# Reordering the stages of the per-expert software pipeline in the MoE main loop (routing, gather, transposes, down-projection, output accumulation)

A Trainium2 kernel in Tile, reviewed for correctness before it was run.

## The reference

~~~python
import jax, jax.numpy as jnp
from jax import lax
import numpy as np
D_MODEL = 1024
BATCH = 1
SEQ = 512
DEPTH = 1
CHUNK = 64
D_MIX = D_MODEL
D_RNN = D_MIX // 2
RNN_BLOCKS = 8
RNN_BLOCK = D_RNN // RNN_BLOCKS
CONV_WIDTH = 4
RG_C = 8.0
N_HEADS = 8
HEAD_DIM = 64
D_ATTN = N_HEADS * HEAD_DIM
IDX_HEADS = 8
IDX_DIM = 64
TOPK_KEYS_MAX = 256
Q_BLOCK = 128
N_EXPERTS = 32
TOPK_EXPERTS = 4
D_FF = D_MODEL
SWIGLU_ALPHA = 1.702
SWIGLU_LIMIT = 7.0
MOE_BLOCK = 256
EPS = 1e-6
IN_SPLITS = [D_RNN, D_RNN, D_ATTN, D_ATTN, D_ATTN, IDX_HEADS * IDX_DIM, IDX_DIM, IDX_HEADS]
D_IN = sum(IN_SPLITS)
kernel_name = "hybrid_rglru_dsa_moe_adaln"
def rms_norm(x, g):
    xf = x.astype(jnp.float32)
    y = xf * lax.rsqrt(jnp.mean(xf * xf, axis=-1, keepdims=True) + EPS)
    return (y * g.astype(jnp.float32)).astype(x.dtype)
def rg_lru_branch(xr, xg, conv_w, conv_b, w_a, b_a, w_x, b_x, lam):
    B, S, _ = xr.shape
    xc = lax.conv_general_dilated(
        xr, conv_w[:, None, :].astype(xr.dtype), window_strides=(1,),
        padding=[(CONV_WIDTH - 1, 0)], dimension_numbers=("NWC", "WIO", "NWC"),
        feature_group_count=D_RNN) + conv_b
    xb = xc.reshape(B, S, RNN_BLOCKS, RNN_BLOCK)
    r = jax.nn.sigmoid((jnp.einsum("bshi,hij->bshj", xb, w_a).reshape(B, S, D_RNN) + b_a).astype(jnp.float32))
    i = jax.nn.sigmoid((jnp.einsum("bshi,hij->bshj", xb, w_x).reshape(B, S, D_RNN) + b_x).astype(jnp.float32))
    log_a = -RG_C * r * jax.nn.softplus(-lam.astype(jnp.float32))
    a = jnp.exp(log_a)
    mult = jnp.sqrt(-jnp.expm1(2.0 * log_a))
    u = mult * i * xc.astype(jnp.float32)
    def combine(left, right):
        a1, b1 = left
        a2, b2 = right
        return a1 * a2, a2 * b1 + b2
    _, h = lax.associative_scan(combine, (a, u), axis=1)
    return (jax.nn.gelu(xg.astype(jnp.float32)) * h).astype(xr.dtype)
def dsa_attention(q, k, v, q_idx, k_idx, w_idx):
    B, S = q.shape[0], q.shape[1]
    n_sel = min(TOPK_KEYS_MAX, S // 4)
    n_qb = S // Q_BLOCK
    key_chunk = jnp.arange(S) // CHUNK
    k_idx_f = k_idx.astype(jnp.float32)
    gather = jax.vmap(lambda t, idx: t[idx])
    def to_blocks(t):
        return jnp.swapaxes(t.reshape((B, n_qb, Q_BLOCK) + t.shape[2:]), 0, 1)
    def one_block(args):
        qb, qib, wb, bi = args
        q_chunk = (bi * Q_BLOCK + jnp.arange(Q_BLOCK)) // CHUNK
        s = jnp.einsum("bqhd,bsd->bqhs", qib.astype(jnp.float32), k_idx_f) * (IDX_DIM ** -0.5)
        score = jnp.einsum("bqh,bqhs->bqs", wb.astype(jnp.float32) * (IDX_HEADS ** -0.5), jax.nn.relu(s))
        admissible = key_chunk[None, :] <= q_chunk[:, None]
        score = jnp.where(admissible[None], score, -jnp.inf)
        _, sel = lax.top_k(score, n_sel)
        valid = (sel // CHUNK) <= q_chunk[None, :, None]
        ks = gather(k, sel)
        vs = gather(v, sel)
        logits = jnp.einsum("bqhd,bqkhd->bqhk", qb, ks).astype(jnp.float32) * (HEAD_DIM ** -0.5)
        logits = jnp.where(valid[:, :, None, :], logits, -jnp.inf)
        p = jax.nn.softmax(logits, axis=-1).astype(v.dtype)
        return jnp.einsum("bqhk,bqkhd->bqhd", p, vs)
    out = lax.map(one_block, (to_blocks(q), to_blocks(q_idx), to_blocks(w_idx), jnp.arange(n_qb)))
    return jnp.swapaxes(out, 0, 1).reshape(B, S, D_ATTN)
def moe_ffn(h, w_router, b_router, w1, b1, w2, b2):
    T, D = h.shape
    logits = (h @ w_router + b_router).astype(jnp.float32)
    top_val, top_e = lax.top_k(logits, TOPK_EXPERTS)
    gates = jax.nn.softmax(top_val, axis=-1).astype(h.dtype)
    TK = T * TOPK_EXPERTS
    e_flat = top_e.reshape(TK)
    tok_flat = jnp.arange(TK, dtype=jnp.int32) // TOPK_EXPERTS
    order = jnp.argsort(e_flat, stable=True)
    e_sorted = e_flat[order]
    counts = jnp.bincount(e_flat, length=N_EXPERTS)
    group_start = jnp.cumsum(counts) - counts
    padded = (counts + MOE_BLOCK - 1) // MOE_BLOCK * MOE_BLOCK
    pad_end = jnp.cumsum(padded)
    pad_start = pad_end - padded
    dest = pad_start[e_sorted] + jnp.arange(TK, dtype=jnp.int32) - group_start[e_sorted]
    n_rows = TK + N_EXPERTS * MOE_BLOCK
    n_blocks = n_rows // MOE_BLOCK
    row_tok = jnp.full((n_rows,), T, jnp.int32).at[dest].set(tok_flat[order])
    row_gate = jnp.zeros((n_rows,), h.dtype).at[dest].set(gates.reshape(TK)[order])
    block_e = jnp.minimum(jnp.searchsorted(pad_end, jnp.arange(n_blocks, dtype=jnp.int32) * MOE_BLOCK, side="right"), N_EXPERTS - 1)
    h_pad = jnp.concatenate([h, jnp.zeros((1, D), h.dtype)], axis=0)
    def expert_block(args):
        tok, gate, e = args
        u = h_pad[tok] @ w1[e] + b1[e]
        u_glu = jnp.minimum(u[:, ::2], SWIGLU_LIMIT)
        u_lin = jnp.clip(u[:, 1::2], -SWIGLU_LIMIT, SWIGLU_LIMIT)
        act = u_glu * jax.nn.sigmoid(SWIGLU_ALPHA * u_glu) * (u_lin + 1)
        return (act @ w2[e] + b2[e]) * gate[:, None]
    y = lax.map(expert_block, (row_tok.reshape(n_blocks, MOE_BLOCK), row_gate.reshape(n_blocks, MOE_BLOCK), block_e))
    return jax.ops.segment_sum(y.reshape(n_rows, D), row_tok, num_segments=T + 1)[:T]
def hybrid_layer(x, c, w_ada, b_ada, norm1_g, w_in, conv_w, conv_b, w_rg_a, b_rg_a, w_rg_x, b_rg_x,
                 lru_lambda, q_norm_g, k_norm_g, kidx_norm_g, rg_out_g, attn_out_g, w_out, norm2_g,
                 w_router, b_router, w1, b1, w2, b2):
    B, S, D = x.shape
    mod = jax.nn.silu(c) @ w_ada + b_ada
    sh1, sc1, g1, sh2, sc2, g2 = jnp.split(mod[:, None, :], 6, axis=-1)
    h = rms_norm(x, norm1_g) * (1 + sc1) + sh1
    z = h @ w_in
    xr, xg, q, k, v, qi, ki, wi = jnp.split(z, [int(s) for s in np.cumsum(IN_SPLITS)[:-1]], axis=-1)
    y_rnn = rg_lru_branch(xr, xg, conv_w, conv_b, w_rg_a, b_rg_a, w_rg_x, b_rg_x, lru_lambda)
    q = rms_norm(q.reshape(B, S, N_HEADS, HEAD_DIM), q_norm_g)
    k = rms_norm(k.reshape(B, S, N_HEADS, HEAD_DIM), k_norm_g)
    v = v.reshape(B, S, N_HEADS, HEAD_DIM)
    qi = qi.reshape(B, S, IDX_HEADS, IDX_DIM)
    ki = rms_norm(ki, kidx_norm_g)
    y_attn = dsa_attention(q, k, v, qi, ki, wi)
    mix = jnp.concatenate([rms_norm(y_rnn, rg_out_g), rms_norm(y_attn, attn_out_g)], axis=-1) @ w_out
    x = x + g1 * mix
    h2 = rms_norm(x, norm2_g) * (1 + sc2) + sh2
    ff = moe_ffn(h2.reshape(B * S, D), w_router, b_router, w1, b1, w2, b2).reshape(B, S, D)
    return x + g2 * ff
def setup_inputs(seed: int = 0) -> dict:
    key = jax.random.key(seed)
    ks = jax.random.split(key, 26)
    f32 = jnp.float32
    L = DEPTH
    def nrm(k, shape, scale):
        return jax.random.normal(k, shape, f32) * scale
    a_c = jax.random.uniform(ks[12], (L, D_RNN), f32, 0.81, 0.998)
    sig = a_c ** (1.0 / RG_C)
    return {
        "x": nrm(ks[0], (BATCH, SEQ, D_MODEL), 1.0),
        "c": nrm(ks[1], (BATCH, D_MODEL), 1.0),
        "w_ada": nrm(ks[2], (L, D_MODEL, 6 * D_MODEL), 0.5 * D_MODEL ** -0.5),
        "b_ada": nrm(ks[3], (L, 6 * D_MODEL), 0.02),
        "norm1_g": 1.0 + nrm(ks[4], (L, D_MODEL), 0.02),
        "w_in": nrm(ks[5], (L, D_MODEL, D_IN), D_MODEL ** -0.5),
        "conv_w": nrm(ks[6], (L, CONV_WIDTH, D_RNN), CONV_WIDTH ** -0.5),
        "conv_b": nrm(ks[7], (L, D_RNN), 0.02),
        "w_rg_a": nrm(ks[8], (L, RNN_BLOCKS, RNN_BLOCK, RNN_BLOCK), RNN_BLOCK ** -0.5),
        "b_rg_a": nrm(ks[9], (L, D_RNN), 0.02),
        "w_rg_x": nrm(ks[10], (L, RNN_BLOCKS, RNN_BLOCK, RNN_BLOCK), RNN_BLOCK ** -0.5),
        "b_rg_x": nrm(ks[11], (L, D_RNN), 0.02),
        "lru_lambda": jnp.log(sig) - jnp.log1p(-sig),
        "q_norm_g": 1.0 + nrm(ks[13], (L, HEAD_DIM), 0.02),
        "k_norm_g": 1.0 + nrm(ks[14], (L, HEAD_DIM), 0.02),
        "kidx_norm_g": 1.0 + nrm(ks[15], (L, IDX_DIM), 0.02),
        "rg_out_g": 1.0 + nrm(ks[16], (L, D_RNN), 0.02),
        "attn_out_g": 1.0 + nrm(ks[17], (L, D_ATTN), 0.02),
        "w_out": nrm(ks[18], (L, D_MIX, D_MODEL), D_MIX ** -0.5),
        "norm2_g": 1.0 + nrm(ks[19], (L, D_MODEL), 0.02),
        "w_router": nrm(ks[20], (L, D_MODEL, N_EXPERTS), D_MODEL ** -0.5),
        "b_router": nrm(ks[21], (L, N_EXPERTS), 0.01),
        "w1": nrm(ks[22], (L, N_EXPERTS, D_MODEL, 2 * D_FF), D_MODEL ** -0.5),
        "b1": nrm(ks[23], (L, N_EXPERTS, 2 * D_FF), 0.02),
        "w2": nrm(ks[24], (L, N_EXPERTS, D_FF, D_MODEL), D_FF ** -0.5),
        "b2": nrm(ks[25], (L, N_EXPERTS, D_MODEL), 0.02),
    }
def reference(x, c, w_ada, b_ada, norm1_g, w_in, conv_w, conv_b, w_rg_a, b_rg_a, w_rg_x, b_rg_x,
              lru_lambda, q_norm_g, k_norm_g, kidx_norm_g, rg_out_g, attn_out_g, w_out, norm2_g,
              w_router, b_router, w1, b1, w2, b2):
    for l in range(DEPTH):
        x = hybrid_layer(x, c, w_ada[l], b_ada[l], norm1_g[l], w_in[l], conv_w[l], conv_b[l],
                         w_rg_a[l], b_rg_a[l], w_rg_x[l], b_rg_x[l], lru_lambda[l], q_norm_g[l],
                         k_norm_g[l], kidx_norm_g[l], rg_out_g[l], attn_out_g[l], w_out[l], norm2_g[l],
                         w_router[l], b_router[l], w1[l], b1[l], w2[l], b2[l])
    return x
_drawn_inputs = setup_inputs
def setup_inputs(seed=0):
    import zlib
    import numpy as np
    out = dict(_drawn_inputs(seed))
    spreads = {}
    factors = {'norm1_g': 3.487,
     'conv_b': 3.69,
     'b_rg_a': 8.0,
     'b_rg_x': 8.0,
     'q_norm_g': 8.0,
     'k_norm_g': 8.0,
     'kidx_norm_g': 4.812,
     'rg_out_g': 8.0,
     'attn_out_g': 8.0,
     'norm2_g': 3.954,
     'b_router': 7.618,
     'b1': 8.0,
     'b2': 43.744}
    for name, (base, spread) in spreads.items():
        noise = np.random.default_rng([zlib.crc32(name.encode()), seed]).standard_normal(out[name].shape)
        drawn = base * np.exp(spread * noise) if base else spread * noise
        out[name] = __import__('jax').numpy.asarray(drawn.astype(out[name].dtype))
    for name, factor in factors.items():
        out[name] = (out[name] * factor).astype(out[name].dtype)
    return out
~~~

## The kernel before

This version passed the check below.

Parts that the change does not touch are left out, as marked.

~~~python
from contextlib import ExitStack
from functools import partial
import concourse.bass as bass
import concourse.tile as tile
from concourse import mybir
from concourse._compat import with_exitstack
F32 = mybir.dt.float32
F32R = mybir.dt.float32r
BF = mybir.dt.bfloat16
I32 = mybir.dt.int32
AF = mybir.ActivationFunctionType
OP = mybir.AluOpType
AX = mybir.AxisListType
PSUM = bass.MemoryType.PSUM
DRAM = bass.MemoryType.DRAM
S, D, H, HD, E, FF = 512, 1024, 8, 64, 32, 1024
NT = S // 128
KD = D // 128
EPS = 1e-6
NEG = -1.0e30
GONE = -3.0e38
LIMIT = 7.0
GLU_MAX = 6.9999532
CAP = 128
ARENA = 191
SLOT = 16
MAGIC = float(0x5F1FFFF9)
# ... lines 28 to 30 left out
def layer(ctx, tc, x, c, w_ada, b_ada, norm1_g, w_in, conv_w, conv_b, w_rg_a, b_rg_a, w_rg_x, b_rg_x,
# ... lines 32 to 34 left out
    V, A, T, G = nc.vector, nc.scalar, nc.tensor, nc.gpsimd
# ... lines 36 to 39 left out
    const = ctx.enter_context(tc.tile_pool(name="const", bufs=1))
    dram = ctx.enter_context(tc.tile_pool(name="dram", bufs=1, space=DRAM))
    psp = ctx.enter_context(tc.tile_pool(name="psp", bufs=1, space=PSUM))
    base = (nc.sbuf_usable_end - ARENA * 1024) // 1024 * 1024
    views = {}
    h2_d = dram.tile([S, D], F32, name="h2_d")
    mod_d = dram.tile([4, D], F32, name="mod_d")
    out_rows = out[0]
    bk = [psp.tile([128, 512], F32, name=f"bank{i}") for i in range(8)]
# ... lines 49 to 52 left out
    def mem(kb, *shape, dt=F32):
# ... lines 54 to 57 left out
        if key not in views:
            assert kb * 1024 % 32 == 0 and kb * 1024 + n * (2 if dt == BF else 4) <= nc.sbuf_usable_end - base
            views[key] = nc.alloc_sbuf_tensor_at(f"mem{len(views)}", [128, n], dt, offset=base + int(kb * 1024)).ap()
        v = views[key]
# ... lines 62 to 71 left out
    R = [SLOT * i for i in range(7)]
# ... lines 73 to 99 left out
    ident = const.tile([128, 128], F32)
    V.tensor_scalar(ident, jp, 0.0, None, op0=OP.is_equal)
    later = const.tile([128, 128], BF)
    V.tensor_scalar(later, jp, 0.0, None, op0=OP.is_gt)
    onesb = const.tile([128, 128], BF)
    V.memset(onesb, 1.0)
    ones = const.tile([128, 32], F32)
    V.memset(ones, 1.0)
    slots = const.tile([128, 128], BF)
    G.iota(slots, pattern=[[1, 128]], base=0, channel_multiplier=0, allow_small_or_imprecise_dtypes=True)
    tok = const.tile([128, NT], F32)
    G.iota(tok, pattern=[[128, NT]], base=0, channel_multiplier=1, allow_small_or_imprecise_dtypes=True)
    fold = const.tile([128, E], F32)
# ... lines 113 to 115 left out
    g2r = const.tile([128, D], F32)
    def rstd_of(ss, n, name, t=None):
        if t is None:
            t = const.tile([128, 3, ss.shape[-1]], F32, name=name, tag=name, bufs=2)
# ... lines 120 to 138 left out
    cc = const.tile([128, KD], F32)
    nc.scalar.dma_start(cc, at(c, 0, [[KD, 128], [1, KD]]))
    bcols = const.tile([128, 3, KD], F32)
# ... lines 142 to 168 left out
    ss = const.tile([128, NT], F32)
# ... lines 170 to 185 left out
    cs = const.tile([128, KD], F32)
# ... lines 187 to 200 left out
    A1 = const.tile([128, KD], F32)
    B1 = const.tile([128, KD], F32)
# ... lines 203 to 206 left out
    for k in range(KD):
        h = mem(176.75 + 2 * (k % 4), S)
        (G if k % 2 else V).tensor_scalar(h, xT[k], A1[:, k:k + 1], B1[:, k:k + 1], op0=OP.mult, op1=OP.add)
        A.activation(hh[:, k, :], xT[k], AF.Identity, scale=A1[:, k:k + 1], bias=B1[:, k:k + 1])
        V.tensor_sub(hl[:, k, :], h, hh[:, k, :])
    svt = const.tile([128, 43], F32)
# ... lines 213 to 223 left out
    coef = const.tile([128, 4], F32)
    A.activation(coef, svt[:, 28:32], AF.Exp, scale=-1.0)
    A.activation(coef, coef, AF.Ln, bias=1.0)
    V.tensor_scalar(coef, coef, -4.0, None, op0=OP.mult)
    npiece = [0]
# ... lines 229 to 283 left out
    ssk = const.tile([128, NT], F32)
# ... lines 285 to 294 left out
    wis = const.tile([128, NT, H], F32)
# ... lines 296 to 313 left out
    m8s = [[const.tile([128, 8], F32, name=f"m8{i}{j}") for j in range(2)] for i in range(1, NT)]
# ... lines 315 to 330 left out
    def rg_in(b):
        u, m, a = rg_u[:, b], rg_m[:, b], xrp[:, b, 3:]
        A.activation(u, xrp[:, b, 0:S], AF.Identity, scale=cw(0, b), bias=cb(b))
        for j in range(1, 4):
            V.scalar_tensor_tensor(u, xrp[:, b, j:j + S], cw(j, b), u, op0=OP.mult, op1=OP.add)
        pr, pi = bank(4, 5), bank(4, 5)
        T.matmul(pr, bd[:, 0, b, :], u, start=True, stop=True)
        T.matmul(pi, bd[:, 1, b, :], u, start=True, stop=True)
        A.activation(m, pr, AF.Tanh, scale=0.5, bias=bra(b))
        A.activation(pi, pi, AF.Tanh, scale=0.5, bias=brx(b))
        V.scalar_tensor_tensor(u, pi, 1.0, u, op0=OP.add, op1=OP.mult)
        A.activation(a, m, AF.Exp, scale=coef[:, b:b + 1], bias=coef[:, b:b + 1])
        A.activation(m, m, AF.Tanh, scale=coef[:, b:b + 1], bias=coef[:, b:b + 1])
        A.activation(pr, a, AF.Square)
        V.scalar_tensor_tensor(m, pr, 1.0, m, op0=OP.add, op1=OP.mult)
# ... lines 346 to 387 left out
    brt = const.tile([128, E], F32)
    nc.scalar.dma_start(brt, at(b_router, 0, [[0, 128], [1, E]]))
    nc.scalar.dma_start(wrt, w_router[0].rearrange("(p k) e -> p k e", k=KD))
    b1q = const.tile([128, 512], F32)
# ... lines 392 to 399 left out
    def norm_heads(z, name, kb, tmp):
        sa = const.tile([128, NT * H], F32, name="sa" + name)
# ... lines 402 to 438 left out
    ssA = const.tile([128, NT], F32)
# ... lines 440 to 488 left out
    def attend(i):
# ... lines 490 to 492 left out
        sums = const.tile([128, 2, H], F32, name="sums", tag="sums", bufs=2)
        for h in range(H):
# ... lines 495 to 500 left out
            P, PT = Ps[natt[0] % 4], PTs[natt[0] % 4]
            low = const.tile([128, 1], F32, name="low", tag="low", bufs=4)
            V.tensor_tensor_reduce(P[:, :n], p[:, :n], mask[i], -float(HD ** -0.5), 3.0e38, OP.add, OP.min, low)
            A.activation(P[:, :n], P[:, :n], AF.Exp, scale=-1.0, bias=low, accum_out=sums[:, 0, h:h + 1])
            pp = bank(4, 5)
            for j in range(i + 1):
# ... lines 507 to 514 left out
    selb = const.tile([128, NT, E], BF)
    gts = const.tile([128, NT, E], F32)
    c0 = const.tile([128, E], F32)
    def router_weights():
        cols = const.tile([128, 2, KD], F32, name="cols2")
# ... lines 520 to 526 left out
    def mix_tile(i, wh, wl):
        y = yB[:, i]
        ssB = const.tile([128, 1], F32, name="ssB", tag="ssB", bufs=2)
# ... lines 530 to 543 left out
    def router_tile(i):
# ... lines 545 to 552 left out
        ss2 = const.tile([128, 1], F32, name="ss2", tag="ss2", bufs=2)
# ... lines 554 to 558 left out
        lg = const.tile([128, E], F32, name="lgr", tag="lgr", bufs=2)
# ... lines 560 to 562 left out
        m8 = const.tile([128, 12], F32, name="m8r", tag="m8r", bufs=2)
# ... lines 564 to 566 left out
        mr = const.tile([128, E], F32, name="mr", tag="mr", bufs=2)
        V.match_replace(mr, m8[:, 0:8], lg, GONE)
        V.tensor_scalar(selb[:, i, :], mr, 0.5 * GONE, None, op0=OP.is_lt)
        st = const.tile([128, 6], F32, name="str", tag="str", bufs=2)
        A.activation(st[:, 2:6], m8[:, 0:4], AF.Exp, bias=m8[:, 8:9], accum_out=st[:, 0:1])
        A.activation(lg, lg, AF.Exp, bias=m8[:, 8:9])
        for q in range(2):
            ns = slice(q * 512, (q + 1) * 512)
# ... lines 575 to 593 left out
        mix_tile(i, *half_b)
    router_tile(3)
    mix_tile(0, *half_b)
    for i in (2, 1, 0):
        router_tile(i)
    pos = const.tile([128, NT, E], F32)
    pay = const.tile([128, NT, E, 5], BF)
    for i in range(NT):
        G.memset(pay[:, i, :, 0], float(i))
        G.tensor_copy(pay[:, i, :, 1], tok[:, 0:1].to_broadcast([128, E]))
    pp, pn = bank(2, 3), bank(2, 3)
    for i in range(NT):
        c = slice(i * E, (i + 1) * E)
        for j in range(i):
            T.matmul(pp[:, c], onesb, selb[:, j, :], start=(j == 0), stop=False)
        T.matmul(pp[:, c], later, selb[:, i, :], start=(i == 0), stop=True)
        T.matmul(pn[:, c], upto_me, selb[:, i, :], start=True, stop=(i == NT - 1))
        for j in range(i + 1, NT):
            T.matmul(pn[:, c], onesb, selb[:, j, :], start=False, stop=(j == NT - 1))
    un = mem(150, NT, E)
    df = mem(150.5, NT, E)
    V.tensor_add(un, pn[:, :NT * E].rearrange("p (i e) -> p i e", i=NT), tok[:, :, None].to_broadcast([128, NT, E]))
    V.tensor_sub(df, pp[:, :NT * E].rearrange("p (i e) -> p i e", i=NT), un)
    V.tensor_mul(df, df, selb)
    V.tensor_add(pos, df, un)
    rem = mem(151, NT, E)
    V.tensor_copy(pay[:, :, :, 2], gts)
    V.tensor_sub(rem, gts, pay[:, :, :, 2])
    V.tensor_copy(pay[:, :, :, 3], rem)
    V.tensor_sub(rem, rem, pay[:, :, :, 3])
    V.tensor_copy(pay[:, :, :, 4], rem)
    cnt = const.tile([128, E], F32)
    pc = bank(2, 3)
    for j in range(NT):
        T.matmul(pc[:, :E], onesb, selb[:, j, :], start=(j == 0), stop=(j == NT - 1))
    V.tensor_copy(cnt, pc[:, :E])
    dump("gts", gts)
    dump("pos", pos)
    NB, BT = CAP // 32, 32
    idx_all = const.tile([128, E], I32)
    idx_h = const.tile([128, 2, E], I32)
    gate_h = const.tile([128, 2, E], F32)
    nblk = const.tile([128, E], F32)
    wk0 = const.tile([128, E], F32)
    pows = const.tile([128, 8], F32)
    packed = const.tile([128, E // 8], F32)
    packi = const.tile([128, E // 8], I32)
    spread = const.tile([128, 2, 2, 2, BT], F32)
    mvec = const.tile([128, 1], F32)
    xgs = [mem(144, D), mem(112, D), mem(116, D)]
    xTs = [mem(124 + 4 * j, KD, CAP) for j in range(2)]
    aT = mem(132, NB, 2, 128)
    biasb = [mem(136 + 2 * j, 512) for j in range(2)]
    act = mem(140, NB, 256)
    ys = [mem(120 + 2 * j, 512) for j in range(2)]
    g2h = mem(187, 512)
    b2f = mem(183, D)
    gT = mem(189, S)
    nslot = [0]
    slots_at = (R[0], R[1], R[3], R[2], R[5], R[4], R[6], 148, 164)
    out_half = out_rows.rearrange("s (m n) -> (s m) n", m=2)
    V.tensor_scalar(nblk, cnt, float(BT), None, op0=OP.is_gt)
    for j in range(2, NB):
        V.tensor_scalar(wk0, cnt, float(j * BT), None, op0=OP.is_gt)
        V.tensor_add(nblk, nblk, wk0)
    for j in range(8):
        G.memset(pows[:, j:j + 1], float(4 ** j))
    V.tensor_mul(nblk.rearrange("p (g j) -> p g j", j=8), nblk.rearrange("p (g j) -> p g j", j=8),
                 pows[:, None, :].to_broadcast([128, E // 8, 8]))
    V.reduce_sum(packed, nblk.rearrange("p (g j) -> p g j", j=8), axis=AX.X)
    V.tensor_copy(packi, packed)
    for m in range(2):
        G.tensor_copy(spread[:, :, :, m, :], ident.rearrange("p (r b t) -> p r b t", r=2, b=2))
    for j in range(4):
        G.memset(mvec[32 * j:32 * j + 32], float(j % 2))
    for j in range(2):
        nc.scalar.dma_start(g2h[64 * j:64 * j + 64, :], at(mod_d, 3 * D, [[512, 2], [0, 32], [1, 512]]))
    codes = {}
    def arm_of(e):
        g, j = e // 8, e % 8
        if g not in codes:
            codes[g] = nc.values_load(packi[0:1, g:g + 1], engines=[mybir.EngineType.PE], min_val=0, max_val=4 ** 8 - 1)
        return {mybir.EngineType.PE: (codes[g] >> (2 * j)) & 3}
    def wslot(blocks, n, src):
        nslot[0] += 1
        kb = slots_at[(nslot[0] - 1) % len(slots_at)]
        t = [mem(kb + 8 * j, blocks, n) for j in range(2)]
        for j in range(2):
            nc.sync.dma_start(t[j], src(j))
        return t
    def route(e0, n, place=None, load=None):
        place = place or (lambda i, e: pos[:, i, e:e + 1])
        load = load or (lambda i, e: pay[:, i, e, :])
        p = bank(4, 5)
        for e in range(e0, e0 + n):
            oh = mem(181 + e % 2, NT, CAP, dt=BF)
            for i in range(NT):
                V.tensor_scalar(oh[:, i, :], slots, place(i, e), None, op0=OP.is_equal)
            for i in range(NT):
                T.matmul(p[:, (e - e0) * 8:(e - e0) * 8 + 5], oh[:, i, :], load(i, e),
                         start=(i == 0), stop=(i == NT - 1))
        v = const.tile([128, 8, 5], F32, name="rtv", tag="rtv", bufs=2)
        tg = const.tile([128, 2, 8], F32, name="rtg", tag="rtg", bufs=2)
        G.memset(tg, 0.0)
        V.tensor_copy(v[:, :n], p[:, :8 * n].rearrange("p (n c) -> p n c", c=8)[:, :, 0:5])
        V.scalar_tensor_tensor(tg[:, 0, :n], v[:, :n, 0], 128.0, v[:, :n, 1], op0=OP.mult, op1=OP.add)
        V.tensor_copy(idx_all[:, e0:e0 + n], tg[:, 0, :n])
        V.tensor_add(v[:, :n, 2], v[:, :n, 2], v[:, :n, 3])
        V.tensor_add(tg[:, 1, :n], v[:, :n, 2], v[:, :n, 4])
        p = bank(4, 5)
        for r in range(2):
            T.matmul(p[:, 16 * r:16 * r + 16], spread[:, r].rearrange("p b m t -> p (b m t)"),
                     tg.rearrange("p c e -> p (c e)"), start=True, stop=True)
        u = p[:, 0:32].rearrange("p (r c e) -> p r c e", r=2, c=2)
        V.tensor_scalar(idx_h[:, :, e0:e0 + n], u[:, :, 0, :n], 2.0, mvec, op0=OP.mult, op1=OP.add)
        V.tensor_copy(gate_h[:, :, e0:e0 + n], u[:, :, 1, :n])
    def gather(e, to):
        G.indirect_dma_start(out=xgs[to], out_offset=None, in_=h2_d,
                             in_offset=bass.IndirectOffsetOnAxis(ap=idx_all[:, e:e + 1], axis=0))
    def turn_x(e, frm):
        for q in range(2):
            p = bank(4, 5).rearrange("p (k t) -> p k t", k=4)
            for k in range(4):
                T.transpose(p[:, k, :], xgs[frm][:, 4 * q + k::KD], ident)
            (V.tensor_copy if q else A.copy)(xTs[e % 2][:, 4 * q:4 * q + 4], p)
    def bias(e, cols):
        p = bank(4, 5)
        for n in range(4):
            T.matmul(p[32 * n:32 * n + 32, :], cols(n).to_broadcast([128, 32]), b1q, start=True, stop=True)
        A.copy(biasb[e % 2], p)
    w1_v = w1[0].rearrange("e (p k) n -> e p k n", k=KD)
    w2_v = w2[0].rearrange("e (n p c) d -> e p n c d", n=4, c=2)
    def load_up(src):
        return [t for q in range(4) for t in wslot(1, 2 * FF, lambda j: src[:, 2 * q + j:2 * q + j + 1, :])]
    def load_down(src):
        return [t for q in range(2) for t in wslot(2, D, lambda j: src[:, 2 * q + j])]
    def up_blocks(e, w, blocks):
        xT = xTs[e % 2]
        for k in range(KD):
            for b in range(blocks):
                for n in range(4):
                    T.matmul(bk[b][32 * n:32 * n + 32, :], xT[:, k, BT * b:BT * b + BT], w[k][:, 0, n * 512:(n + 1) * 512],
                             start=(k == 0), stop=(k == KD - 1))
    def glu(e):
        for b in range(NB):
            V.tensor_add(bk[b], bk[b], biasb[e % 2])
            u = bk[b].rearrange("p (f two) -> p f two", two=2)
            A.activation(act[:, b], u[:, :, 0], AF.Gelu_apprx_sigmoid)
            V.tensor_scalar(u[:, :, 1], u[:, :, 1], LIMIT + 1.0, 1.0 - LIMIT, op0=OP.min, op1=OP.max)
            V.scalar_tensor_tensor(act[:, b], act[:, b], GLU_MAX, u[:, :, 1], op0=OP.min, op1=OP.mult)
    def turn_act():
        for r in range(2):
            p = bank(4, 5).rearrange("p (b c t) -> p b c t", b=2, c=2)
            for b in range(2):
                for c in range(2):
                    T.transpose(p[:, b, c], act[:, 2 * r + b, c::2], ident)
            (V.tensor_copy if r else A.copy)(aT[:, 2 * r:2 * r + 2], p)
    def down_pairs(w, pairs):
        for n in range(4):
            for c in range(2):
                for r in range(pairs):
                    for b in range(2):
                        for m in range(2):
                            o = 64 * b + 32 * m
                            T.matmul(bk[6 + r][o:o + 32, :], aT[:, 2 * r + b, c, BT * n:BT * n + BT],
                                     w[n][:, c, m * 512:(m + 1) * 512], start=(n + c == 0), stop=(n + c == 4))
    def add_out(e):
        for r in range(2):
            V.scalar_tensor_tensor(ys[r], bk[6 + r], gate_h[:, r, e:e + 1], g2h, op0=OP.mult, op1=OP.mult)
            G.indirect_dma_start(out=out_half, out_offset=bass.IndirectOffsetOnAxis(ap=idx_h[:, r, e:e + 1], axis=0),
                                 in_=ys[r], in_offset=None, compute_op=OP.add)
    def gated_bias():
        nc.scalar.dma_start(b2f[0:E], b2[0])
        V.tensor_mul(b2f[0:E], b2f[0:E], g2r[0:E])
        p = bank(2, 3)
        for i in range(NT):
            T.transpose(p[0:E, i * 128:(i + 1) * 128], gts[:, i, :], ident)
        A.copy(gT[0:E], p[0:E])
        for i in range(NT):
            for n in range(2):
                p = bank(2, 3)
                ns = slice(n * 512, (n + 1) * 512)
                T.matmul(p, gT[0:E, i * 128:(i + 1) * 128], b2f[0:E, ns], start=True, stop=True)
                V.tensor_add(part[:, i, ns], part[:, i, ns], p)
            nc.scalar.dma_start(out_rows[i * 128:(i + 1) * 128, :], part[:, i])
    route(0, 1)
    gather(0, 2)
    route(1, 3)
    turn_x(0, 2)
    gather(1, 1)
    gather(2, 0)
    gated_bias()
    ident_cols = lambda e: lambda n: ident[:, 32 * n + e:32 * n + e + 1]
    bias(0, ident_cols(0))
    for e in range(E + 1):
        if e < E:
            w = load_up(w1_v[e])
            for arm in tc.Switch(arm_of(e), NB):
                up_blocks(e, w, arm + 1)
            glu(e)
        if e % 4 == 1 and e + 3 < E:
            route(e + 3, 4)
        if e + 1 < E:
            turn_x(e + 1, (e + 1) % 2)
            bias(e + 1, ident_cols(e + 1))
        if e + 3 < E:
            gather(e + 3, (e + 1) % 2)
        if e:
            w = load_down(w2_v[e - 1])
            for arm in tc.Switch(arm_of(e - 1), NB):
                down_pairs(w, arm // 2 + 1)
            add_out(e - 1)
        if e < E:
            turn_act()
    nb = const.tile([128, E], F32)
    upto = const.tile([128, E], F32)
    wk = mem(112, E)
    ones_e = mem(112.25, E)
    V.memset(ones_e, 1.0)
    V.tensor_scalar(nb, cnt, float(CAP), None, op0=OP.is_gt)
    for j in range(2, S // CAP):
        V.tensor_scalar(wk, cnt, float(j * CAP), None, op0=OP.is_gt)
        V.tensor_add(nb, nb, wk)
    V.tensor_tensor_scan(upto, ones_e, nb, 0.0, OP.mult, OP.add)
    more = const.tile([128, 1], I32)
    V.tensor_copy(more, upto[:, E - 1:E])
    now = const.tile([128, 1], F32)
    V.memset(now, 0.0)
    quart = const.tile([128, 4], F32)
    V.memset(quart, 0.0)
    for n in range(4):
        V.memset(quart[32 * n:32 * n + 32, n:n + 1], 1.0)
    blocks = nc.values_load(more[0:1, 0:1], min_val=0, max_val=S * 4 // (CAP + 1))
    with tc.For_i(0, blocks, 1):
        col = const.tile([128, 4], F32)
        sel = const.tile([128, 4], F32)
        ei = const.tile([128, 1], I32)
        hot = mem(112.5, E)
        V.tensor_scalar(wk, upto, now, None, op0=OP.is_le)
        V.reduce_sum(col[:, 0:1], wk, axis=AX.X)
        V.tensor_mul(wk, wk, nb)
        V.reduce_sum(col[:, 1:2], wk, axis=AX.X)
        V.tensor_sub(col[:, 2:3], col[:, 1:2], now)
        V.tensor_scalar(col[:, 2:3], col[:, 2:3], -1.0, float(CAP), op0=OP.add, op1=OP.mult)
        V.tensor_scalar(now, now, 1.0, None, op0=OP.add)
        V.tensor_copy(ei, col[:, 0:1])
        V.tensor_scalar(hot, slots[:, 0:E], col[:, 0:1], None, op0=OP.is_equal)
        V.tensor_mul(wk, hot, fold)
        V.reduce_sum(col[:, 3:4], wk, axis=AX.X)
        V.tensor_scalar(sel, quart, col[:, 3:4], None, op0=OP.mult)
        posE = mem(113, NT)
        payE = mem(113.5, NT, 5, dt=BF)
        for i in range(NT):
            V.tensor_mul(wk, hot, pos[:, i, :])
            V.reduce_sum(posE[:, i:i + 1], wk, axis=AX.X)
            for m in range(5):
                V.tensor_mul(wk, hot, pay[:, i, :, m])
                V.reduce_sum(col[:, 1:2], wk, axis=AX.X)
                V.tensor_copy(payE[:, i, m:m + 1], col[:, 1:2])
        V.tensor_scalar(posE, posE, col[:, 2:3], None, op0=OP.add)
        ev = nc.values_load(ei[0:1, 0:1], engines=[mybir.EngineType.SP], min_val=0, max_val=E - 1)
        route(0, 1, lambda i, e: posE[:, i:i + 1], lambda i, e: payE[:, i, :])
        gather(0, 0)
        turn_x(0, 0)
        bias(0, lambda n: sel[:, n:n + 1])
        up_blocks(0, load_up(w1[0, bass.ds(ev, 1)].rearrange("e (p k) n -> p (e k) n", k=KD)), NB)
        glu(0)
        turn_act()
        down_pairs(load_down(w2[0, bass.ds(ev, 1)].rearrange("e (n p c) d -> p (e n) c d", n=4, c=2)), 2)
        add_out(0)
_INS = ['x', 'c', 'w_ada', 'b_ada', 'norm1_g', 'w_in', 'conv_w', 'conv_b', 'w_rg_a', 'b_rg_a', 'w_rg_x', 'b_rg_x',
        'lru_lambda', 'q_norm_g', 'k_norm_g', 'kidx_norm_g', 'rg_out_g', 'attn_out_g', 'w_out', 'norm2_g',
        'w_router', 'b_router', 'w1', 'b1', 'w2', 'b2']
def kernel(**inputs):
    import numpy as np
    import concourse.bacc as bacc
    from concourse.bass_utils import run_bass_kernel_spmd
    nc = bacc.Bacc("TRN2", target_bir_lowering=False, num_devices=1)
    arrays, args = {}, []
    for name in _INS:
        a = np.ascontiguousarray(inputs[name])
        arrays[f"in_{name}_dram"] = a
        args.append(nc.dram_tensor(f"in_{name}_dram", a.shape, mybir.dt.from_np(a.dtype), kind="ExternalInput").ap())
    args.append(nc.dram_tensor("out_0_dram", (1, S, D), F32, kind="ExternalOutput").ap())
    with tile.TileContext(nc) as tc:
        layer(tc, *args)
    r = run_bass_kernel_spmd(nc, [arrays], core_ids=[0])
    return r.results[0]["out_0_dram"]
~~~

## The change

The change rearranges each trip of the expert loop so that the down-projection of expert e-1 follows directly after the up-projection and GLU of expert e. The tensor engine then has matmuls to run while the vector and scalar engines finish the activation. The transposes for the next expert, the prefetch gather and the routing of the next four experts move behind it. The arithmetic of every stage is left as it was.

~~~diff
--- before.py
+++ after.py
@@ -790,22 +790,23 @@
             w = load_up(w1_v[e])
             for arm in tc.Switch(arm_of(e), NB):
                 up_blocks(e, w, arm + 1)
             glu(e)
-        if e % 4 == 1 and e + 3 < E:
-            route(e + 3, 4)
-        if e + 1 < E:
-            turn_x(e + 1, (e + 1) % 2)
-            bias(e + 1, ident_cols(e + 1))
-        if e + 3 < E:
-            gather(e + 3, (e + 1) % 2)
         if e:
             w = load_down(w2_v[e - 1])
             for arm in tc.Switch(arm_of(e - 1), NB):
                 down_pairs(w, arm // 2 + 1)
-            add_out(e - 1)
+        if e + 1 < E:
+            turn_x(e + 1, (e + 1) % 2)
+            bias(e + 1, ident_cols(e + 1))
         if e < E:
             turn_act()
+        if e:
+            add_out(e - 1)
+        if e + 3 < E:
+            gather(e + 3, (e + 1) % 2)
+        if e % 4 == 1 and e + 3 < E:
+            route(e + 3, 4)
     nb = const.tile([128, E], F32)
     upto = const.tile([128, E], F32)
     wk = mem(112, E)
     ones_e = mem(112.25, E)
~~~

## The check

The check is the build for the chip, then a run in the instruction-level simulator with its race detector on. The run must end, and the outputs must be finite and agree with the reference within bounds. The ways it can end:

A. it passes
B. a data race: two accesses to the same memory (SBUF, PSUM or DRAM) that nothing orders, a PSUM bank conflict among them
C. a semaphore race: a wait that different increments can meet, or an increment or clear that is not ordered with a wait and can change what the wait sees
D. deadlock or hang: instructions wait on each other for ever, whether the build finds the cycle, the simulator stops, or the run times out
E. NaN or inf turns up in an output or on the way
F. wrong values: finite, but they differ from the reference by more than the check allows
G. a read of memory that was never written or still holds another tile's data, or an access out of bounds
H. the build refuses the kernel: no space, an operand or instruction that the hardware rules do not allow, or a check of the builder such as low-precision accumulation
I. the chip stops the program with an error

## The review, before the run

The change only permutes calls, so the question is whether each call still finds its inputs written. The framework orders accesses by the order of the code: it protects a read from an earlier write, and a later write from an earlier read. It cannot supply a value whose writer comes later.

**`act`, `aT`.** `glu(e)` writes `act` and `turn_act()` reads it later in the same trip. `down_pairs` for e-1 reads `aT` before `turn_act()` of trip e overwrites it. Safe.

**`bk[6]`, `bk[7]`.** `down_pairs` of e-1 writes them. `add_out(e - 1)` reads them after `turn_act()`, still in the same trip and before the next `down_pairs`. `turn_x`, `bias` and `turn_act` use `bank(4, 5)`, so nothing between them touches banks 6 and 7. Safe.

**`xTs`, `biasb`.** `turn_x(e + 1, ...)` and `bias(e + 1, ...)` write parity (e+1)%2. The current up-projection and GLU use parity e%2. Safe.

**`xgs`.** `turn_x(e + 1, (e + 1) % 2)` reads the buffer before `gather(e + 3, (e + 1) % 2)` refills it, and the refill is consumed two trips later. Safe.

**Weight slots.** `load_up` and `load_down` are still called in the same sequence, so the `nslot` rotation is unchanged.

**`ys`, `gate_h`, `idx_h`.** `add_out(e - 1)` uses columns routed at least two trips earlier. Unselected tokens get positions behind the selected ones through `un`, so each slot has a distinct token. This satisfies the unique-destination rule for accumulating scatters in the Trainium skill's "DMA: Bandwidth & Descriptors".

**Pools and deadlock.** `rtv` and `rtg` have two slots each and are used only inside `route`. The other buffers here are fixed addresses or single-slot constants. No new slot cycle appears.

**`idx_all`, the least trusted place.** Its only writer is in `route`: `V.tensor_copy(idx_all[:, e0:e0 + n], tg[:, 0, :n])`. The tile comes from `idx_all = const.tile([128, E], I32)` with no memset. `gather` reads one column: `ap=idx_all[:, e:e + 1]`.

Before the loop, `route(0, 1)` fills column 0 and `route(1, 3)` fills columns 1 to 3. The trips then run as follows:
- e=0: `gather(3, 1)` reads column 3, which is written.
- e=1: `gather(4, 0)` reads column 4. The call that writes columns 4 to 7 is `route(e + 3, 4)`, that is `route(4, 4)`, and it now stands after the gather in the same trip. Column 4 has never been written.
- e=2, 3, 4: columns 5, 6 and 7 are written by then.
- e=5: `gather(8, 0)` again precedes `route(8, 4)`.

The same happens for experts 12, 16, 20, 24 and 28. In the old order the `route` block stood above the `gather` line, so column e+3 was ready exactly in the trip that needed it.

The framework sees a read of column 4 followed by a write and orders the write after the read. That rules out a race but fixes the wrong order. Other columns of `idx_all` are already written, so the tile has its slot and the build has no obvious reason to object.

In the simulator, the 128 indices at column 4 are the fill pattern of unwritten memory. A NaN bit pattern read as int32 is a huge or negative row number, while `h2_d` has 512 rows. The gather has no bounds clamp. The run should stop on the unwritten read or on the out-of-range row. If neither were caught, expert 4 would take the wrong rows and the output would be wrong, but that is a later symptom.

Numerics are untouched elsewhere, and the overflow loop `tc.For_i(0, blocks, 1)` still calls `route(0, 1, ...)` before `gather(0, 0)`.

Chances: A 3%, B 2%, C 1%, D 2%, E 2%, F 4%, G 84%, H 1%, I 1%.

Forecast: G

## The result

The version read memory that it had not written, or went out of bounds.

~~~text
RuntimeError: Attempt to read data for sbuf tensor idx_all_3023 (id: 235) accessed memory that's uninitialized
~~~

## The repair

A later version passed the same check. Against the failing version:

~~~diff
--- before.py
+++ after.py
@@ -798,20 +798,20 @@
         if e + 1 < E:
             turn_x(e + 1, (e + 1) % 2)
             bias(e + 1, ident_cols(e + 1))
         if e < E:
             turn_act()
         if e:
             add_out(e - 1)
         if e + 3 < E:
             gather(e + 3, (e + 1) % 2)
-        if e % 4 == 1 and e + 3 < E:
-            route(e + 3, 4)
+        if e % 4 == 0 and e + 4 < E:
+            route(e + 4, 4)
     nb = const.tile([128, E], F32)
     upto = const.tile([128, E], F32)
     wk = mem(112, E)
     ones_e = mem(112.25, E)
     V.memset(ones_e, 1.0)
     V.tensor_scalar(nb, cnt, float(CAP), None, op0=OP.is_gt)
     for j in range(2, S // CAP):
         V.tensor_scalar(wk, cnt, float(j * CAP), None, op0=OP.is_gt)
         V.tensor_add(nb, nb, wk)
~~~

## Why

**The fault.** Each column of `idx_all` used in the main loop is written only inside `route`, by `V.tensor_copy(idx_all[:, e0:e0 + n], tg[:, 0, :n])`. The tile is made by `idx_all = const.tile([128, E], I32)`, and no line shown clears it. `gather` reads one column as the row indices of an indirect DMA: `ap=idx_all[:, e:e + 1]`.

The failing version ends each trip with this pair, gather first:

`if e + 3 < E:` / `gather(e + 3, (e + 1) % 2)`
`if e % 4 == 1 and e + 3 < E:` / `route(e + 3, 4)`

Both calls have the same first expert, e + 3, whenever the second condition holds.

**The count.** Before the loop, `route(0, 1)` writes column 0 and `route(1, 3)` writes columns 1 to 3.
- Trip e=0: `gather(3, 1)` reads column 3, which is written.
- Trip e=1: `gather(4, 0)` reads column 4. Its only writer, `route(4, 4)`, comes next in the code.

So column 4 has never been written when it is read, and the simulator reports a read of uninitialized memory in `idx_all_3023`. The same inversion recurs at e=5, 9, 13, 17, 21 and 25, for columns 8, 12, 16, 20, 24 and 28. The framework derives its ordering from the code order. It sees a read and then a write, and makes the write wait for the read. No race is left to report, and no value is supplied.

In the passing version the `route` block stood above the `gather` line in the same trip. Column e + 3 was then ready just in time, with no trip to spare.

**The repair.** The changed lines are `if e % 4 == 0 and e + 4 < E:` and `route(e + 4, 4)`. The block stays after `gather`, but each group of four is routed at the end of the previous trip:
- End of e=0: `route(4, 4)` writes columns 4 to 7, before `gather(4, 0)` in e=1.
- End of e=4: `route(8, 4)` writes columns 8 to 11, before `gather(8, 0)` in e=5.
- End of e=24: `route(28, 4)` writes columns 28 to 31. At e=28 the condition `e + 4 < E` is false, since 32 is not below 32.

Up to the end of the main loop every column is written once and before its gather, by the same calls as in the version that passed. This cures the fault; it does not hide the read.

Both halves of the edit are needed. With `e % 4 == 0` but still `route(e + 3, 4)`, the end of e=0 would write columns 3 to 6, and `gather(7, 1)` in e=4 would come before `route(7, 4)` (not run).

Putting the `route` block back above `gather` in the new order should also supply the columns (not run).

**What has nothing to do with it.** The repair leaves the rest of the reordering as it was: `down_pairs` ahead of `turn_x` and `bias`, `turn_act()` ahead of `add_out(e - 1)`, and `gather` after `add_out`. That version passed, so those moves are cleared.

**What is not settled.** The message names the tensor, but neither the column nor the trip. That it is column 4 at e=1 comes from counting the code. Nothing shown says what the run would have done past that read.

## On a chip

The harm would be real: the gather for expert 4, and for the first expert of each later group, would take its row numbers from whatever those SBUF bytes last held. This can yield wrong rows of `h2_d`, or row numbers outside it. The missing write rests on the code; no chip run is shown.

## The review in hindsight

The review named the fault, the trip and the letter. The deciding step was to write out, for each trip, which column `gather` reads and which `route` call has written it by then: "Column 4 has never been written." It also saw why the framework could not help, because it "orders the write after the read".

It gave two possible stops, "the unwritten read or on the out-of-range row". The tool reported the first. The buffers it called safe, such as `xgs`, `act`, `aT` and banks 6 and 7, are used in the same order in the repaired version, which passed. No real flaw shows.

## What to carry to other kernels

When stages of a software-pipelined loop are reordered, list for each prefetch the index it reads and the last call before it that writes that index, and start with the first trip in which the prologue no longer covers it. A producer that fills several columns at once can have no slack on the first column of each group, so moving it below its consumer in the same trip can break that column while the others of the group are still written in time. Automatic dependency tracking follows the code order, so it keeps such an inversion free of races but does not make the value exist. If the producer must come later in the trip, shift both its condition and its index so that it runs for the next trip, and check that its own inputs are ready that early and that it overwrites nothing still to be read.
